# A change to a kernel

A Trainium2 kernel in raw Bass. Each change is traced through the code before it is run; then its result is given, and at the end why.

## The inputs

From the reference program:

~~~python
D_MODEL = 1024
BATCH = 1
SEQ = 256
DEPTH = 4
GRID_W = 64
CTX_LEN = 256
N_MIXERS = 3
N_MLA_LAYERS = (DEPTH + 2) // 3
N_NA_LAYERS = (DEPTH + 1) // 3
N_SWA_LAYERS = DEPTH // 3
D_FF = -(-8 * D_MODEL // (3 * 256)) * 256
NORM_EPS = 1e-6
ROPE_THETA = 10000.0
NEG_INF = -1e30
Q_BLOCK = 128
MLA_HEADS = D_MODEL // 128
MLA_Q_LORA = D_MODEL // 4
MLA_KV_LORA = D_MODEL // 4
MLA_NOPE = 128
MLA_ROPE = 64
MLA_V = 128
NA_HEADS = D_MODEL // 64
NA_HEAD_DIM = 64
NA_WIN_ROWS = 8
NA_WIN_COLS = 16
SWA_HEADS = D_MODEL // 64
SWA_KV_HEADS = SWA_HEADS // 8
SWA_HEAD_DIM = 64
SWA_WINDOW = 128
SWA_BLOCK = 128
kernel_name = "hybrid_mla_na_swa_dit_trunk"
_drawn_inputs = setup_inputs
def setup_inputs(seed: int = 0) -> dict:
    key = jax.random.key(seed)
    keys = iter(jax.random.split(key, 32))
    D = D_MODEL
    def normal(shape, std=1.0):
        return jax.random.normal(next(keys), shape, jnp.float32) * std
    def weight(shape, fan_in, gain=1.0):
        return normal(shape, gain * fan_in ** -0.5)
    def norm_gain(shape):
        return 1.0 + normal(shape, 0.05)
    return {
        "x": normal((BATCH, SEQ, D)),
        "c": normal((BATCH, D)),
        "ctx": normal((BATCH, CTX_LEN, D)),
        "c_ctx": normal((D,)),
        "w_mod": weight((DEPTH, D, 6 * D), D, 0.5),
        "b_mod": normal((DEPTH, 6 * D), 0.02),
        "g_pre_mix": norm_gain((DEPTH, D)),
        "g_post_mix": norm_gain((DEPTH, D)),
        "g_pre_ffn": norm_gain((DEPTH, D)),
        "g_post_ffn": norm_gain((DEPTH, D)),
        "w_ffn_in": weight((DEPTH, D, 2 * D_FF), D),
        "w_ffn_out": weight((DEPTH, D_FF, D), D_FF),
        "mla_w_in": weight((N_MLA_LAYERS, D, MLA_Q_LORA + MLA_KV_LORA + MLA_ROPE), D),
        "mla_g_q": norm_gain((N_MLA_LAYERS, MLA_Q_LORA)),
        "mla_w_uq": weight((N_MLA_LAYERS, MLA_Q_LORA, MLA_HEADS * (MLA_NOPE + MLA_ROPE)), MLA_Q_LORA),
        "mla_g_kv": norm_gain((N_MLA_LAYERS, MLA_KV_LORA)),
        "mla_w_ukv": weight((N_MLA_LAYERS, MLA_KV_LORA, MLA_HEADS * (MLA_NOPE + MLA_V)), MLA_KV_LORA),
        "mla_w_o": weight((N_MLA_LAYERS, MLA_HEADS * MLA_V, D), MLA_HEADS * MLA_V),
        "na_w_qkv": weight((N_NA_LAYERS, D, 3 * NA_HEADS * NA_HEAD_DIM), D),
        "na_rpb": normal((N_NA_LAYERS, NA_HEADS, 2 * NA_WIN_ROWS - 1, 2 * NA_WIN_COLS - 1), 0.1),
        "na_w_o": weight((N_NA_LAYERS, NA_HEADS * NA_HEAD_DIM, D), NA_HEADS * NA_HEAD_DIM),
        "swa_w_qkv": weight((N_SWA_LAYERS, D, (SWA_HEADS + 2 * SWA_KV_HEADS) * SWA_HEAD_DIM), D),
        "swa_sink": normal((N_SWA_LAYERS, SWA_HEADS), 0.5),
        "swa_w_o": weight((N_SWA_LAYERS, SWA_HEADS * SWA_HEAD_DIM, D), SWA_HEADS * SWA_HEAD_DIM),
    }
def setup_inputs(seed=0):
    import zlib
    import numpy as np
    out = dict(_drawn_inputs(seed))
    spreads = {}
    factors = {'mla_g_q': 6.902, 'na_rpb': 8.0, 'swa_sink': 24.796}
    for name, (base, spread) in spreads.items():
        noise = np.random.default_rng([zlib.crc32(name.encode()), seed]).standard_normal(out[name].shape)
        drawn = base * np.exp(spread * noise) if base else spread * noise
        out[name] = jnp.asarray(drawn.astype(out[name].dtype))
    for name, factor in factors.items():
        out[name] = (out[name] * factor).astype(out[name].dtype)
    return out
~~~

## The kernel

This version passes the check below. Parts that the changes do not touch are left out, as marked.

~~~python
import concourse.bass as bass
from concourse import mybir
from contextlib import ExitStack
F32 = mybir.dt.float32
F32R = mybir.dt.float32r
ALU = mybir.AluOpType
ACT = mybir.ActivationFunctionType
AX = mybir.AxisListType
D_MODEL, SEQ, CTX, DEPTH = 1024, 256, 256, 4
TOK = SEQ + CTX
DT = D_MODEL // 128
D_FF = -(-8 * D_MODEL // (3 * 256)) * 256
FT = D_FF // 128
# ... lines 14 to 17 left out
MLA_HEADS, HEADS, HD, KV_HEADS = D_MODEL // 128, D_MODEL // 64, 64, D_MODEL // 64 // 8
WIN_ROWS, WIN_COLS = 8, 16
GRID_ROWS = SEQ // GRID_W
BIAS_ROWS = 2 * GRID_ROWS - 1
BIAS_COLS = 2 * GRID_W - 1
# ... lines 23 to 28 stand in the diff
class Signal:
    def __init__(self, sem, known):
        self.sem, self.known, self.count = sem, known, 0
    def mark(self, label, by=1):
        self.count += by
        self.known[label] = self.count
        return self.sem, by
    def at(self, label):
# ... lines 37 to 46 stand in the diff
    out = []
# ... lines 48 to 82 left out
        for j2 in range(FT):
# ... lines 84 to 92 left out
def trunk(nc, a, out, known):
    ctx = ExitStack()
    with ctx:
# ... lines 96 to 102 left out
        hH, hL = sb("hH", [128, DT, TOK], F32R), sb("hL", [128, DT, TOK], F32R)
        wR = sb("wR", [128, RAW, 1024])
        wH, wL = sb("wH", [128, SPLIT, 1024], F32R), sb("wL", [128, SPLIT, 1024], F32R)
# ... lines 106 to 111 left out
        sq = sb("sq", [128, 2, TOK])
        modrow = sq[:, 1, :]
        tmp = sb("tmp", [128, 2, TOK])
        acc = sb("acc", [128, TOK])
# ... lines 116 to 121 left out
        def at(name, shape, kib, dt=F32):
            return nc.alloc_sbuf_tensor_at(name, shape, dt, offset=base + kib * 1024)
        aH, aL = at("aH", [128, FT, TOK], 0, F32R), at("aL", [128, FT, TOK], 44, F32R)
        q, k = at("q", [128, DT, TOK], 0), at("k", [128, DT, TOK], 16)
        v = at("v", [128, 4, D_MODEL], 32)
        P = at("P", [128, 3, 2, TOK], 48)
        PT = at("PT", [128, 2, 6, 256], 60)
        BM = at("BM", [128, 2, 2, 256], 72)
        kd = at("kd", [128, 2, TOK], 76)
        latH, latL = at("latH", [128, 4, TOK], 48, F32R), at("latL", [128, 4, TOK], 56, F32R)
# ... lines 132 to 138 stand in the diff
        bank = [ctx.enter_context(nc.psum_tensor(f"bank{i}", [128, 512], F32)) for i in range(8)]
        STAT, RB1, RB2, AUX = bank[4], bank[5], bank[6], bank[7]
        table = nc.dram_tensor("bias_table", (HEADS, BIAS_ROWS * BIAS_COLS), F32, kind="Internal").ap()
# ... lines 142 to 146 left out
        loaded = [ctx.enter_context(nc.semaphore(f"loaded{i}")) for i in range(RAW)]
        modloaded = [sig(f"modloaded{i}") for i in range(2)]
# ... lines 149 to 155 stand in the diff
        a_sq, a_h, a_gate, a_exp, a_pt, a_misc = [sig(n) for n in ("a_sq", "a_h", "a_gate", "a_exp", "a_pt", "a_misc")]
        v_copy, v_x, v_h, v_norm, v_step, v_mod = [sig(n) for n in ("v_copy", "v_x", "v_h", "v_norm", "v_step", "v_mod")]
        v_soft, v_ffn = sig("v_soft"), sig("v_ffn")
        g_norm, g_x, g_h, g_soft, g_bias, g_misc = [sig(n) for n in ("g_norm", "g_x", "g_h", "g_soft", "g_bias", "g_misc")]
        chunks = weight_chunks(a)
        first = {}
        for c, (l, what, i, _) in enumerate(chunks):
            first.setdefault((l, what), c)
        load_count, per_slot = [], [0] * RAW
        for c, ch in enumerate(chunks):
            per_slot[c % RAW] += 16 * len(ch[3])
# ... lines 167 to 172 stand in the diff
            frees.append(free)
        for l in range(DEPTH):
            if KIND[l] == MLA:
                for t in range(4):
                    tile((l, "lat", t), (v_copy, (l, "lat", t)))
# ... lines 178 to 180 left out
                        tile((l, "uq", t, part), (v_copy, (l, "uq", t, part)))
                for t in range(4):
                    for part in range(4):
                        tile((l, "ukv", t, part), (v_copy, (l, "ukv", t, part)))
            else:
# ... lines 186 to 192 left out
                else:
                    for t in range(KV_HEADS):
                        tile((l, "kd", t), (v_copy, (l, "kd", t)))
                    tile((l, "vs", 0), (v_copy, (l, "vs", 0)))
# ... lines 197 to 206 stand in the diff
                whole_with[l, what, i] = c
# ... lines 208 to 213 left out
            elif what == "out" and i % 3 == 2:
# ... lines 215 to 220 stand in the diff
            return SEQ if l == DEPTH - 1 else TOK
        def spans(l):
            return [(0, 0, SEQ)] if l == DEPTH - 1 else [(0, 0, SEQ), (1, SEQ, TOK)]
# ... lines 224 to 229 stand in the diff
            rounds = [(l, 1), (l, 2)] + ([(l + 1, 0)] if l < DEPTH - 1 else [])
# ... lines 231 to 234 left out
        @block.sync
# ... lines 236 to 242 stand in the diff
            def load_mod(part):
# ... lines 244 to 288 left out
            for l in range(DEPTH):
# ... lines 290 to 304 left out
                c0, turns = first[l, "in"], 2 * FT // 6
# ... lines 306 to 312 stand in the diff
                for c in range(c0 + 6 * turns, first[l, "out"]):
# ... lines 314 to 316 left out
                with sp.Fori(0, DT // 2) as i:
# ... lines 318 to 324 stand in the diff
                if l < DEPTH - 1:
                    for c in range(c0 + 3 * DT, c0 + 3 * DT + RAW):
                        load_chunk(c)
            for i in range(2):
                sp.wait_ge(*v_copy.at(("out", i, 1)))
                sp.dma_start(out[0, i * 128:i * 128 + 128, :], xrow[:, i, :]).then_inc(*stored.mark(i, 16))
# ... lines 331 to 342 stand in the diff
                if t % 2 in sq_reader:
                    act.wait_ge(*sq_reader[t % 2])
                act.activation(sq[:, t % 2, 0:n], x[:, t, 0:n], ACT.Square).then_inc(*a_sq.mark((key, t)))
# ... lines 346 to 365 left out
            act.wait_ge(*v_copy.at("small"))
# ... lines 367 to 375 stand in the diff
                N = width(l)
# ... lines 377 to 443 left out
                        output(todo[n - 3][1])
# ... lines 445 to 458 stand in the diff
                chunk_phase(l, "o", squares("o"))
                split_hi(first[l, "in"] + AHEAD)
# ... lines 461 to 511 stand in the diff
                pool.tensor_tensor(rstd[:, 0:n], mean[:, 0:n], expo8[:, 0:n], ALU.pow).then_inc(*g_norm.mark(key))
# ... lines 513 to 517 left out
            def add_y(key, n):
                for t in range(1, DT, 2):
                    pool.wait_ge(*v_step.at((key, "gy", t)))
                    pool.tensor_tensor(x[:, t, 0:n], x[:, t, 0:n], y[:, t, 0:n], ALU.add).then_inc(*g_x.mark((key, t)))
            pool.memset(cpad[:, :, :], 0.0).then_inc(*g_misc.mark("cpad"))
# ... lines 523 to 529 stand in the diff
                norm_lo((l, "mix"), TOK)
# ... lines 531 to 539 left out
                if heads(l) == 2:
# ... lines 541 to 549 left out
                    for n, w in enumerate(todo):
# ... lines 551 to 555 left out
                        for qh in range(2 if rt == 2 else 1):
                            cut = slice(0, 512) if rt < 2 else slice(qh * 256, qh * 256 + 256)
                            pool.wait_ge(*v_soft.at((l, "recip", u, 1)))
                            pool.tensor_scalar(P[:, u % 3, 1, cut], P[:, u % 3, 1, cut],
                                               rsum[:, u % 2, 1, qh:qh + 1], None, ALU.mult)\
# ... lines 561 to 577 stand in the diff
        @block.vector
        def _(dve):
# ... lines 580 to 604 left out
                        dve.tensor_copy(hH[:, t - 2, 0:n], y[:, t - 2, 0:n]).then_inc(*v_h.mark((key, "hi", t - 2)))
# ... lines 606 to 626 left out
            def mod_columns(m, r):
                dve.wait_ge(*pe_aux.at((m, r, "modT")))
                src = AUX[:, :].rearrange("p (j i u) -> p i j u", j=4, i=4)[:, :, :, 0:2]
                dst = modT[:, 2 * r:2 * r + 2, :, :].rearrange("p a (b j) s -> p (a b) j s", b=2)
                b = bT[:, m * 48 + r * 16:m * 48 + r * 16 + 16].rearrange("p (i j) -> p i j", j=4)
# ... lines 632 to 641 stand in the diff
                    dve.wait_ge(*v_step.at((rotated[-1], "r3")))
                dve.tensor_tensor(tmp[:, 0, 0:256], AUX[:, 0:256], sin, ALU.mult).then_inc(*v_step.mark((key, "r1")))
# ... lines 644 to 653 left out
            for t in range(DT):
                dve.wait_ge(*pe_aux.at(("x", t)))
# ... lines 656 to 661 stand in the diff
                N = width(l)
                modulate((l, "mix"), TOK)
                j = l // 3
                if KIND[l] == MLA:
                    for t in range(4):
                        copy_tile(lat[:, t, :], (l, "lat", t))
                    copy_tile(kpe[:, :], (l, "pe", 0))
                    dve.wait_ge(*pe_aux.at((l, "latstat", 3)))
                    dve.tensor_scalar(mean[:, :], STAT[:, 0:8], EPS, None, ALU.add).then_inc(*v_norm.mark(((l, "lat"), "mean")))
# ... lines 671 to 685 left out
                        copy_tile(q[:, 2 * t, 0:N], (l, "uq", t, 0), 0, N)
                        copy_tile(q[:, 2 * t + 1, 0:N], (l, "uq", t, 1), 0, N)
                        copy_tile(qpe[:, t, 0:N], (l, "uq", t, 2), 0, N)
                        rotate(qpe[:, t, 0:256], (l, "qpe", t))
                    for t in range(4):
                        copy_tile(k[:, 2 * t, :], (l, "ukv", t, 0))
                        copy_tile(k[:, 2 * t + 1, :], (l, "ukv", t, 1))
                        for half in range(2):
# ... lines 694 to 704 stand in the diff
                            .then_inc(*v_copy.mark((l, "q latents", t)))
                        dve.tensor_copy(q[:, t, 256:512], src[:, 256:512]).then_inc(*v_copy.mark((l, "q", t)))
# ... lines 707 to 710 left out
                else:
# ... lines 712 to 715 left out
                    for t in range(KV_HEADS):
# ... lines 717 to 724 stand in the diff
                todo = units(l)
                bias_units = [w for w in todo if w[2] < 2] if KIND[l] == NA else []
                def maxima(u, g, rt):
                    for hh in range(H):
                        S = bank[(2 * (u % 2) + hh) if H == 2 else u % 2]
# ... lines 730 to 800 left out
                def outputs(what, which):
# ... lines 802 to 810 stand in the diff
                        if t == 0:
                            dve.tensor_copy(acc[:, 0:N], sq[:, 0, 0:N]).then_inc(*v_step.mark((l, what, "acc", 0)))
                        else:
                            dve.wait_ge(*v_step.at((l, what, "acc", t - 1)))
# ... lines 815 to 838 stand in the diff
# ... lines 839 to 842 left out
        def _(pe):
            mm = nc.tensor.matmul
            def three(o, wh, wl, mh, ml, start, stop):
# ... lines 846 to 854 stand in the diff
# ... lines 855 to 879 left out
            def h_ready(key, t):
                if t % 2:
# ... lines 882 to 894 stand in the diff
# ... lines 895 to 933 left out
            norm_x((0, "mix"), TOK)
# ... lines 935 to 953 stand in the diff
                def col_phase(what, n, mH, mL, i=0):
                    c = first[l, what] + i
                    while chunks[c][:2] == (l, what):
# ... lines 957 to 963 stand in the diff
                    col_phase("pe", TOK, hH, hL)
# ... lines 965 to 975 left out
# ... lines 976 to 991 stand in the diff
                            rotation(qpe[:, t - 1, 0:256], (l, "qpe", t - 1), (l, "uq", t - 1, 2))
# ... lines 993 to 1009 stand in the diff
                                    tok = 2 * (part - 2) + tt
# ... lines 1011 to 1017 stand in the diff
                            rotation(qpe[:, 3, 0:256], (l, "qpe", 3), (l, "uq", 3, 2))
                elif KIND[l] == NA:
# ... lines 1020 to 1022 left out
                    for half in range(2):
# ... lines 1024 to 1039 stand in the diff
                            last.then_inc(w_used, 1)
                else:
# ... lines 1042 to 1049 left out
                    for t in range(KV_HEADS):
# ... lines 1051 to 1054 left out
                        else:
# ... lines 1056 to 1069 stand in the diff
                H = heads(l)
# ... lines 1071 to 1148 left out
                norm_y(l, "o", N)
# ... lines 1150 to 1172 stand in the diff
            for t in range(DT):
                pe.wait_ge(*x_ready((DEPTH, "mix"), t))
            for i in range(2):
                for half in range(2):
                    for b in range(4):
# ... lines 1178 to 1184 stand in the diff
    c[:, C_ID:C_ID + 128] = np.eye(128)
# ... lines 1186 to 1222 left out
    known = {}
# ... lines 1224 to 1231 left out
~~~

## The check

Each version is built for the chip and then run in the instruction-level simulator with its race detector on. The run must end, and the outputs must be finite and agree with the reference within bounds. A version can fail by a data race, a semaphore race, a deadlock, NaN or inf, wrong values, a read of memory that it has not written, or a refusal by the build. The simulator fills memory that was never written with NaN and refuses most reads of bytes that still belong to an earlier tile. The race detector takes semaphore waits and drains, with what follows from them, as order. Queue order serves between TensorE's matmuls and transposes, except in the row-tile case below; on another engine it does not order a compute instruction's write after an earlier compute instruction's read, whatever the distance. It also counts as data races, when nothing orders them, two engines on one PSUM bank and 32-partition quadrant, reads included; two matmuls from different row tiles of one tiling mode into one bank and quadrant; and two Pool instructions in which different Q7 cores both read or both write the same 16 partitions, the cores being counted from each operand's start partition. A wait on an engine's compute instruction covers its earlier compute instructions. Most reads of SBUF or PSUM bytes last written under another tensor's name are refused, padding included.

## Change 1, to the kernel above

~~~diff
--- before.py
+++ after.py
@@ -23,6 +23,9 @@
 MLA, NA, SWA = 0, 1, 2
 KIND = [i % 3 for i in range(DEPTH)]
 RAW, SPLIT, AHEAD = 3, 3, 2
+PAIRS = 6
+TURNS = (FT - 2) // PAIRS
+PEELED = FT - TURNS * PAIRS
 MODS = 6 * D_MODEL // 2048
 C_ID, C_ROT, C_COS, C_SIN, C_NAM, C_SWAM = 0, 128, 256, 512, 768, 832
 C_ONE, C_PD, C_PL, C_EXP, C_FLIP, C_END = 1088, 1216, 1217, 1218, 1226, 1354
@@ -37,10 +40,16 @@
         return self.sem, self.value(label)
     def value(self, label):
         return self.known.get(label, 1)
-    def here(self, label):
-        self.known[label] = self.count
-    def looped(self, n):
-        self.count += n
+    def paced(self, i, label, step):
+        first, later = self.value(label), self.value(label[:-1] + (label[-1] + step,))
+        return self.sem, i * (later - first) + first
+    def repeated(self, start, turns, step):
+        body = self.count - start
+        for label, count in list(self.known.items()):
+            if start < count <= self.count:
+                for i in range(1, turns):
+                    self.known[label[:-1] + (label[-1] + i * step,)] = count + i * body
+        self.count = start + turns * body
 def weight_chunks(w):
     def cols(m, c0, n=128, k0=0, kt=DT):
         return m[k0 * 128:(k0 + kt) * 128, c0:c0 + n].rearrange("(k p) n -> p k n", p=128)
@@ -132,7 +141,6 @@
         lat = at("lat", [128, 4, TOK], 64)
         qpe = at("qpe", [128, 4, TOK], 76)
         kpe = at("kpe", [128, TOK], 84)
-        qpe0 = lat
         xrow = at("xrow", [128, 4, D_MODEL], 0)
         grow, brow, srow = at("grow", [128, 128], 16), at("brow", [96, 2, 128], 17), at("srow", [24, 128], 18)
         zero = at("zero", [HEADS, BIAS_ROWS * BIAS_COLS], 20)
@@ -149,7 +157,8 @@
         biasloaded = [sig(f"biasloaded{i}") for i in range(2)]
         inputs_in, rows_in, sink_in = sig("inputs_in"), sig("rows_in"), sig("sink_in")
         table_st, stored = sig("table_st"), sig("stored")
-        w_hi, w_lo, w_used = [ctx.enter_context(nc.semaphore(n)) for n in ("w_hi", "w_lo", "w_used")]
+        w_hi, w_used = [ctx.enter_context(nc.semaphore(n)) for n in ("w_hi", "w_used")]
+        w_lo = [ctx.enter_context(nc.semaphore(f"w_lo{i}")) for i in range(SPLIT)]
         tile_done = sig("tile_done")
         pe_aux = sig("pe_aux")
         pe_s, pe_t, pe_o, pe_mod = sig("pe_s"), sig("pe_t"), sig("pe_o"), sig("pe_mod")
@@ -167,6 +176,14 @@
             load_count.append(per_slot[c % RAW])
         after_norm = [first[l, what] for l in range(DEPTH) for what in (("lat" if KIND[l] == MLA else "q"), "in")]
         size = [sum(s[0] * s[3] for s, _ in ch[3]) for ch in chunks]
+        def lo_of(c, i=0, step=0):
+            return w_lo[c % SPLIT], i * (step // SPLIT) + (c // SPLIT + 1)
+        def split_lo(engine, here, c, i=0, step=0):
+            if c < len(chunks) and here == (c % SPLIT == SPLIT - 1):
+                engine.wait_ge(w_hi, i * step + (c + 1))
+                engine.tensor_tensor(wL[:, c % SPLIT, 0:size[c]], wR[:, c % RAW, 0:size[c]],
+                                     wH[:, c % SPLIT, 0:size[c]].bitcast(F32), ALU.subtract)\
+                    .then_inc(w_lo[c % SPLIT], 1)
         tiles, frees = [], []
         def tile(key, *free):
             tiles.append(key)
@@ -197,10 +214,14 @@
             for t in range(DT):
                 tile((l, "o", t), (v_copy, (l, "o", t)), (a_sq, (l, "o", t)))
             for j in range(2 * FT):
-                tile((l, "in", j), (v_ffn, (l, "a", j // 2)))
+                tile((l, "in", j), (v_ffn, (l, "hi", j // 2)))
             for t in range(DT):
                 tile((l, "out", t), (v_copy, (l, "out", t)), (a_sq, (l, "out", t)))
         number = {key: g for g, key in enumerate(tiles)}
+        place = [(g - key[2] + key[2] % 2 if key[1] == "out" else g) % 4 for g, key in enumerate(tiles)]
+        prior = [max([p for p in range(g) if place[p] == place[g]], default=None) for g in range(len(tiles))]
+        def psum(key):
+            return bank[place[number[key]]]
         whole_with = {}
         for c, (l, what, i, _) in enumerate(chunks):
             if what in ("lat", "pe", "q", "k", "kd", "vs", "o", "in"):
@@ -215,6 +236,12 @@
                 whole_with[l, what, i // 3] = c
         def whole(key):
             return (w_used, whole_with[key] + 1) if key in whole_with else tile_done.at(key)
+        splits_at = {}
+        for c, (l, what, i, _) in enumerate(chunks):
+            key = ((l, what, i, 0) if what in ("uq", "ukv") else (l, what, i // 3) if what == "out" else
+                   (l, what, 4 * (i // 4)) if what == "v" else (l, what, i))
+            if what != "in" and c not in after_norm:
+                splits_at.setdefault(key, []).append(c)
         def x_ready(key, t):
             return g_x.at((key, t)) if t % 2 and key != (0, "mix") else v_x.at((key, t))
         def width(l):
@@ -224,6 +251,8 @@
         def units(l):
             nrt = 2 if l == DEPTH - 1 else 3
             return [(g * nrt + rt, g, rt) for g in range(DT) for rt in range(nrt)]
+        def out_turns(l):
+            return DT // 2 - 1 - (l == DEPTH - 1)
         def heads(l):
             return 1 if KIND[l] == MLA else 2
         def modparts(l):
@@ -236,7 +265,7 @@
         def _(sp):
             def load_chunk(c):
                 if c >= RAW:
-                    sp.wait_ge(w_lo, c - RAW + 1)
+                    sp.wait_ge(*lo_of(c - RAW))
                 for (kt, stride, c0, n), src in chunks[c][3]:
                     dst = wR[:, c % RAW, 0:kt * stride].rearrange("p (k n) -> p k n", k=kt)[:, :, c0:c0 + n]
                     sp.dma_start(dst, src).then_inc(loaded[c % RAW], 16)
@@ -306,7 +335,7 @@
                 w_in = a["w_ffn_in"][l].rearrange("(k p) n -> p k n", p=128)
                 with sp.Fori(0, turns) as i:
                     for b in range(6):
-                        sp.wait_ge(w_lo, i * 6 + (c0 + b - RAW + 1))
+                        sp.wait_ge(*lo_of(c0 + b - RAW, i, 6))
                         slot = wR[:, (c0 + b) % RAW, :].rearrange("p (k n) -> p k n", k=DT)
                         src = w_in[:, :, bass.ds(i * 384 + ((b % 2) * D_FF + (b // 2) * 128), 128)]
                         sp.dma_start(slot, src).then_inc(loaded[(c0 + b) % RAW], 16)
@@ -318,7 +347,7 @@
                     for b in range(6):
                         kg = b % 3
                         kt = min(8, FT - 8 * kg)
-                        sp.wait_ge(w_lo, i * 6 + (c0 + b - RAW + 1))
+                        sp.wait_ge(*lo_of(c0 + b - RAW, i, 6))
                         slot = wR[:, (c0 + b) % RAW, 0:kt * 128].rearrange("p (k n) -> p k n", k=kt)
                         src = w_out[:, 8 * kg:8 * kg + kt, bass.ds(i * 256 + (b // 3) * 128, 128)]
                         sp.dma_start(slot, src).then_inc(loaded[(c0 + b) % RAW], 16)
@@ -331,12 +360,12 @@
             sp.wait_ge(*stored.at(1))
         @block.scalar
         def _(act):
-            def split_hi(c):
+            def split_hi(c, i=0, step=0):
                 if c >= len(chunks):
                     return
-                act.wait_ge(loaded[c % RAW], load_count[c])
+                act.wait_ge(loaded[c % RAW], i * (step // RAW * 16) + load_count[c])
                 if c >= SPLIT:
-                    act.wait_ge(w_used, c - SPLIT + 1)
+                    act.wait_ge(w_used, i * step + (c - SPLIT + 1))
                 act.activation(wH[:, c % SPLIT, 0:size[c]], wR[:, c % RAW, 0:size[c]], ACT.Copy).then_inc(w_hi, 1)
             def norm_squares(key, t, n):
                 act.wait_ge(*x_ready(key, t))
@@ -367,9 +396,8 @@
             act.wait_ge(*g_misc.at("cpad"))
             for s in range(2):
                 act.activation(cpad[:, :, s], sT[:, 8 + 8 * s:16 + 8 * s], ACT.Silu).then_inc(*a_misc.mark(("c", s)))
-            for c in range(AHEAD):
+            for c in range(AHEAD + 1):
                 split_hi(c)
-            split_hi(AHEAD)
             for t in range(DT):
                 norm_squares((0, "mix"), t, TOK)
             for l in range(DEPTH):
@@ -445,14 +473,12 @@
                 sq_reader[1] = pe_aux.at(modparts(l)[-1][:2] + ("modT",))
                 def squares(what):
                     def after(t):
-                        act.wait_ge(*whole((l, what, t)))
                         if t >= 2:
                             act.wait_ge(*v_step.at((l, what, "acc", t - 2)))
                         elif sq_reader.get(t % 2):
                             act.wait_ge(*sq_reader[t % 2])
-                        g = number[l, what, t]
                         act.wait_ge(*v_copy.at((l, what, t)))
-                        act.activation(sq[:, t % 2, 0:N], bank[g % 4][:, 0:N], ACT.Square)\
+                        act.activation(sq[:, t % 2, 0:N], psum((l, what, t))[:, 0:N], ACT.Square)\
                             .then_inc(*a_sq.mark((l, what, t)))
                         sq_reader[t % 2] = v_step.at((l, what, "acc", t))
                     return after
@@ -461,51 +487,54 @@
                 for t in range(DT):
                     norm_squares((l, "ffn"), t, N)
                 norm_h((l, "ffn"), 1, N, spans(l))
-                c0, g0, turns = first[l, "in"], number[l, "in", 0], 2 * FT // 6
-                a_gate.here((l, "gate0"))
-                ffn0 = v_ffn.value((l, "in0"))
-                def pair(c, j, dst, i):
-                    for b in range(2):
-                        cc = c + b + AHEAD
-                        if cc < len(chunks) and cc - AHEAD not in after_norm:
-                            n_in_slot = load_count[cc]
-                            act.wait_ge(loaded[cc % RAW], i * 32 + n_in_slot)
-                            act.wait_ge(w_used, i * 6 + (cc - SPLIT + 1))
-                            act.activation(wH[:, cc % SPLIT, 0:size[cc]], wR[:, cc % RAW, 0:size[cc]], ACT.Copy)\
-                                .then_inc(w_hi, 1)
-                    act.wait_ge(w_used, i * 6 + (c0 + 2 * j + 1))
-                    if j >= 2 or i is not ZERO:
-                        act.wait_ge(v_ffn.sem, i * 6 + (ffn0 + 2 * j - 2))
-                    act.activation(tmp[:, j % 2, 0:N], bank[(g0 + 2 * j) % 4][:, 0:N], ACT.Silu).then_inc(a_gate.sem, 1)
-                    act.wait_ge(v_ffn.sem, i * 6 + (ffn0 + 2 * j + 1))
-                    act.wait_ge(v_ffn.sem, ffn0 + 1)
-                    act.activation(dst, sq[:, j % 2, 0:N], ACT.Copy).then_inc(a_gate.sem, 1)
-                for j in range(FT):
-                    pair(c0 + 2 * j, j, aH[:, j, 0:N], ZERO)
-                a_gate.looped(2 * FT)
+                def gates(j0, n, i=0):
+                    for j in range(j0, j0 + n):
+                        c = first[l, "in"] + 2 * j
+                        for b in range(2):
+                            if c + b not in after_norm:
+                                split_hi(c + b + AHEAD, i, 2 * n)
+                        act.wait_ge(w_used, i * (2 * n) + (c + 1))
+                        if j >= 2:
+                            act.wait_ge(*v_ffn.paced(i, (l, "hi", j - 2), n))
+                        act.activation(tmp[:, j % 2, 0:N], psum((l, "in", 2 * j))[:, 0:N], ACT.Silu)\
+                            .then_inc(*a_gate.mark((l, "silu", j)))
+                gates(0, PEELED)
+                start = a_gate.count
+                with act.Fori(0, TURNS) as i:
+                    gates(PEELED, PAIRS, i)
+                a_gate.repeated(start, TURNS, PAIRS)
                 sq_reader[0] = v_ffn.at((l, "lo", FT - 2))
                 sq_reader[1] = v_ffn.at((l, "lo", FT - 1))
-                for t in range(DT):
-                    for kg in range(3):
-                        split_hi(first[l, "out"] + 3 * t + kg + AHEAD)
-                    squares("out")(t)
+                def out_squares(t0, n, i=0):
+                    for t in range(t0, t0 + n):
+                        for kg in range(3):
+                            split_hi(first[l, "out"] + 3 * t + kg + AHEAD, i, 3 * n)
+                        if t0 == 0:
+                            squares("out")(t)
+                        else:
+                            act.wait_ge(*v_step.paced(i, (l, "out", "acc", t - 2), n))
+                            act.wait_ge(*v_copy.paced(i, (l, "out", t), n))
+                            act.activation(sq[:, t % 2, 0:N], psum((l, "out", t))[:, 0:N], ACT.Square)\
+                                .then_inc(*a_sq.mark((l, "out", t)))
+                out_squares(0, 2)
+                start = a_sq.count
+                with act.Fori(0, out_turns(l)) as i:
+                    out_squares(2, 2, i)
+                a_sq.repeated(start, out_turns(l), 2)
+                for t in range(2 + 2 * out_turns(l), DT, 2):
+                    out_squares(t, 2)
+                sq_reader[0], sq_reader[1] = [v_step.at((l, "out", "acc", DT - 2 + b)) for b in range(2)]
                 if l < DEPTH - 1:
                     split_hi(first[l, "out"] + 3 * DT + AHEAD)
                     for t in range(DT):
                         norm_squares((l + 1, "mix"), t, TOK)
         @block.gpsimd
         def _(pool):
-            def split_lo(c):
-                if c >= len(chunks):
-                    return
-                pool.wait_ge(w_hi, c + 1)
-                pool.tensor_tensor(wL[:, c % SPLIT, 0:size[c]], wR[:, c % RAW, 0:size[c]],
-                                   wH[:, c % SPLIT, 0:size[c]].bitcast(F32), ALU.subtract).then_inc(w_lo, 1)
             def chunk_phase(l, what):
                 c = first[l, what]
                 while c < len(chunks) and chunks[c][:2] == (l, what):
                     if c not in after_norm:
-                        split_lo(c + AHEAD)
+                        split_lo(pool, False, c + AHEAD)
                     c += 1
             def power(key, n=4):
                 pool.wait_ge(*v_norm.at((key, "mean")))
@@ -523,7 +552,7 @@
             pool.memset(zero[:, :], 0.0).then_inc(*g_misc.mark("zero"))
             expo8 = cst[:, C_EXP:C_EXP + 8]
             for c in range(AHEAD + 1):
-                split_lo(c)
+                split_lo(pool, False, c)
             power((0, "mix"))
             for l in range(DEPTH):
                 N = width(l)
@@ -561,17 +590,26 @@
                                 .then_inc(*g_soft.mark((l, u, 1, qh)))
                 chunk_phase(l, "o")
                 power((l, "post", "o"))
-                split_lo(first[l, "in"] + AHEAD)
+                split_lo(pool, False, first[l, "in"] + AHEAD)
                 add_y((l, "ffn"), N)
                 power((l, "ffn"))
                 norm_lo((l, "ffn"), N)
-                c0 = first[l, "in"]
-                n_chunks = 2 * FT + 3 * DT
-                turns = (n_chunks - AHEAD - 6) // 6 if l < DEPTH - 1 else (n_chunks - AHEAD - 6) // 6
-                for c in range(c0 + AHEAD + 1, c0 + n_chunks + AHEAD):
-                    split_lo(c)
+                c = first[l, "in"]
+                for c in range(c + 1, c + 2 * PEELED):
+                    split_lo(pool, False, c + AHEAD)
+                with pool.Fori(0, TURNS) as i:
+                    for b in range(2 * PAIRS):
+                        split_lo(pool, False, c + 1 + b + AHEAD, i, 2 * PAIRS)
+                c = first[l, "out"]
+                for c in range(c, c + 6):
+                    split_lo(pool, False, c + AHEAD)
+                with pool.Fori(0, out_turns(l)) as i:
+                    for b in range(6):
+                        split_lo(pool, False, c + 1 + b + AHEAD, i, 6)
+                for c in range(c + 1 + 6 * out_turns(l), first[l, "out"] + 3 * DT):
+                    split_lo(pool, False, c + AHEAD)
                 power((l, "post", "out"))
-                split_lo(c0 + n_chunks + AHEAD)
+                split_lo(pool, False, first[l, "out"] + 3 * DT + AHEAD)
                 add_y((l + 1, "mix"), N)
                 if l < DEPTH - 1:
                     power((l + 1, "mix"))
@@ -632,10 +670,14 @@
                 dve.tensor_tensor(dst, src, b.unsqueeze(3).broadcast_to([128, 4, 4, 2]), ALU.add)\
                     .then_inc(*v_mod.mark((m, r)))
                 dve.wait_ge(*v_mod.at((m, r)))
-            def copy_tile(dst, key, n0=0, n1=512, m=128):
-                g = number[key]
+            def ahead(key):
+                c = splits_at.get(key)
+                for cc in c or ():
+                    split_lo(dve, True, cc + AHEAD)
+            def copy_tile(dst, key, n0=0, n1=512):
+                ahead(key)
                 dve.wait_ge(*whole(key))
-                dve.tensor_copy(dst, bank[g % 4][0:m, n0:n1]).then_inc(*v_copy.mark(key))
+                dve.tensor_copy(dst, psum(key)[:, n0:n1]).then_inc(*v_copy.mark(key))
             def rotate(tl, key):
                 dve.wait_ge(*pe_aux.at((key, "rot")))
                 if rotated:
@@ -656,6 +698,7 @@
                 dve.tensor_copy(x[:, t, :], bank[1 + t % 3][:, :]).then_inc(*v_x.mark(((0, "mix"), t)))
             mod_rows(0, 0)
             mod_columns(0, 0)
+            split_lo(dve, True, AHEAD)
             coef_a(0, 0)
             dve.wait_ge(*v_mod.at((0, "A", 0)))
             for l in range(DEPTH):
@@ -694,11 +737,12 @@
                             key = (l, "ukv", t, 2 + half)
                             dve.wait_ge(*whole(key))
                             dve.tensor_copy(v[:, 2 * half:2 * half + 2, t * 256:t * 256 + 256],
-                                            bank[number[key] % 4][:, :].rearrange("p (a n) -> p a n", a=2))\
+                                            psum(key)[:, :].rearrange("p (a n) -> p a n", a=2))\
                                 .then_inc(*v_copy.mark(key))
                 elif KIND[l] == NA:
                     for t in range(DT):
-                        src = bank[number[l, "q", t] % 4]
+                        src = psum((l, "q", t))
+                        ahead((l, "q", t))
                         dve.wait_ge(*whole((l, "q", t)))
                         back = bass.AP(q, t * TOK + 127, [[DT * TOK, 128], [128, 2], [-1, 128]])
                         dve.tensor_copy(back, src[:, 0:256].rearrange("p (b n) -> p b n", b=2))\
@@ -717,8 +761,9 @@
                         copy_tile(kd[:, t, :], (l, "kd", t))
                         rotate(kd[:, t, 0:256], (l, "kd", t))
                     key = (l, "vs", 0)
+                    ahead(key)
                     dve.wait_ge(*whole(key))
-                    dve.tensor_copy(v[:, :, 0:128], bank[number[key] % 4][:, :].rearrange("p (a n) -> p a n", a=4))\
+                    dve.tensor_copy(v[:, :, 0:128], psum(key)[:, :].rearrange("p (a n) -> p a n", a=4))\
                         .then_inc(*v_copy.mark(key))
                 H = heads(l)
                 scale = float(NOPE + ROPE) ** -0.5 if KIND[l] == MLA else float(HD) ** -0.5
@@ -802,9 +847,10 @@
                     for t in range(DT):
                         if t == 0:
                             dve.wait_ge(*pe_mod.at(parts[-1]))
+                        ahead((l, what, t))
                         dve.wait_ge(*whole((l, what, t)))
                         for s, t0, t1 in spans(l):
-                            dve.tensor_scalar(y[:, t, t0:t1], bank[number[l, what, t] % 4][:, t0:t1],
+                            dve.tensor_scalar(y[:, t, t0:t1], psum((l, what, t))[:, t0:t1],
                                               coefG[:, which, t, s:s + 1], None, ALU.mult)\
                                 .then_inc(*v_copy.mark((l, what, t)))
                         dve.wait_ge(*a_sq.at((l, what, t)))
@@ -815,24 +861,38 @@
                             dve.tensor_tensor(acc[:, 0:N], acc[:, 0:N], sq[:, t % 2, 0:N], ALU.add)\
                                 .then_inc(*v_step.mark((l, what, "acc", t)))
                 outputs("o", 0)
+                split_lo(dve, True, first[l, "in"] + AHEAD)
                 residual((l, "ffn"), (l, "post", "o"), N)
                 modulate((l, "ffn"), N)
                 if l < DEPTH - 1:
                     coef_a(0, l + 1)
                     dve.wait_ge(*v_mod.at((l + 1, "A", 0)))
-                gate0, c0, g0 = a_gate.value((l, "gate0")), first[l, "in"], number[l, "in", 0]
-                v_ffn.here((l, "in0"))
-                for j2 in range(FT):
-                    dve.wait_ge(w_used, c0 + 2 * j2 + 2)
-                    dve.wait_ge(a_gate.sem, gate0 + 2 * j2 + 1)
-                    if j2 >= 2:
-                        dve.wait_ge(*v_ffn.at((l, "lo", j2 - 2)))
-                    dve.tensor_tensor(sq[:, j2 % 2, 0:N], bank[(g0 + 2 * j2 + 1) % 4][:, 0:N], tmp[:, j2 % 2, 0:N],
-                                      ALU.mult).then_inc(*v_ffn.mark((l, "a", j2)))
-                    dve.wait_ge(a_gate.sem, gate0 + 2 * j2 + 2)
-                    dve.tensor_tensor(aL[:, j2, 0:N], sq[:, j2 % 2, 0:N], aH[:, j2, 0:N].bitcast(F32), ALU.subtract)\
-                        .then_inc(*v_ffn.mark((l, "lo", j2)))
+                def products(j0, n, i=0):
+                    for j in range(j0, j0 + n):
+                        c = first[l, "in"] + 2 * j
+                        for b in range(2):
+                            if c + b not in after_norm:
+                                split_lo(dve, True, c + b + AHEAD, i, 2 * n)
+                        up = psum((l, "in", 2 * j + 1))[:, 0:N]
+                        inner = [p[:, :, :].rearrange("p t n -> p (t n)")[:, bass.ds(i * (n * TOK) + j * TOK, N)]
+                                 for p in (aH, aL)]
+                        dve.wait_ge(w_used, i * (2 * n) + (c + 2))
+                        dve.wait_ge(*a_gate.paced(i, (l, "silu", j), n))
+                        if j >= 2:
+                            dve.wait_ge(*v_ffn.paced(i, (l, "lo", j - 2), n))
+                        dve.tensor_tensor(sq[:, j % 2, 0:N], up, tmp[:, j % 2, 0:N], ALU.mult)\
+                            .then_inc(*v_ffn.mark((l, "a", j)))
+                        dve.tensor_tensor(inner[0], up, tmp[:, j % 2, 0:N], ALU.mult).then_inc(*v_ffn.mark((l, "hi", j)))
+                        dve.wait_ge(*v_ffn.paced(i, (l, "hi", j), n))
+                        dve.tensor_tensor(inner[1], sq[:, j % 2, 0:N], inner[0].bitcast(F32), ALU.subtract)\
+                            .then_inc(*v_ffn.mark((l, "lo", j)))
+                products(0, PEELED)
+                start = v_ffn.count
+                with dve.Fori(0, TURNS) as i:
+                    products(PEELED, PAIRS, i)
+                v_ffn.repeated(start, TURNS, PAIRS)
                 outputs("out", 1)
+                split_lo(dve, True, first[l, "out"] + 3 * DT + AHEAD)
                 residual((l + 1, "mix"), (l, "post", "out"), N)
             for i in range(2):
                 for half in range(2):
@@ -846,9 +906,10 @@
                 mm(o, wh, mh, start=start, stop=False)
                 mm(o, wh, ml, start=False, stop=False)
                 return mm(o, wl, mh, start=False, stop=stop)
-            def free_bank(g):
-                if g >= 4:
-                    for s, label in frees[g - 4]:
+            def free_bank(key):
+                p = prior[number[key]]
+                if p is not None:
+                    for s, label in frees[p]:
                         pe.wait_ge(*s.at(label))
             def slot(c, kt, n):
                 return [w[:, c % SPLIT, 0:kt * n].rearrange("p (k n) -> p k n", k=kt) for w in (wH, wL)]
@@ -882,13 +943,15 @@
                     pe.wait_ge(*v_h.at((key, "lo", t)))
                 else:
                     pe.wait_ge(*g_h.at((key, t)))
-            def column_tile(c, key, n, mH, mL):
-                g = number[key]
-                free_bank(g)
-                pe.wait_ge(w_lo, c + 1)
+            def column_tile(c, key, n, mH, mL, i=0, step=0):
+                if step:
+                    pe.wait_ge(*v_ffn.paced(i, frees[prior[number[key]]][0][1], step // 2))
+                else:
+                    free_bank(key)
+                pe.wait_ge(*lo_of(c, i, step))
                 wh, wl = slot(c, DT, 128)
                 for kt in range(DT):
-                    last = three(bank[g % 4][:, 0:n], wh[:, kt, :], wl[:, kt, :], mH[:, kt, 0:n], mL[:, kt, 0:n],
+                    last = three(psum(key)[:, 0:n], wh[:, kt, :], wl[:, kt, :], mH[:, kt, 0:n], mL[:, kt, 0:n],
                                  kt == 0, kt == DT - 1)
                 last.then_inc(w_used, 1)
             def mod_product(part):
@@ -935,19 +998,17 @@
             for l in range(DEPTH):
                 N = width(l)
                 key = (l, "mix")
-                def done(c, ins):
-                    pass
                 def first_two(what, n, ready):
-                    c, g = first[l, what], number[l, what, 0]
+                    c = first[l, what]
                     for i in range(2):
-                        free_bank(g + i)
+                        free_bank((l, what, i))
                     w = [slot(c + i, DT, 128) for i in range(2)]
                     for kt in range(DT):
                         ready(kt)
                         for i in range(2):
                             if kt == 0:
-                                pe.wait_ge(w_lo, c + i + 1)
-                            last = three(bank[(g + i) % 4][:, 0:n], w[i][0][:, kt, :], w[i][1][:, kt, :],
+                                pe.wait_ge(*lo_of(c + i))
+                            last = three(psum((l, what, i))[:, 0:n], w[i][0][:, kt, :], w[i][1][:, kt, :],
                                          hH[:, kt, 0:n], hL[:, kt, 0:n], kt == 0, kt == DT - 1)
                             if kt == DT - 1:
                                 last.then_inc(w_used, 1)
@@ -957,7 +1018,8 @@
                         column_tile(c, (l, what, i), n, mH, mL)
                         c += 1
                         i += 1
-                ready = lambda kt: h_ready(key, kt)
+                def ready(kt):
+                    h_ready(key, kt)
                 if KIND[l] == MLA:
                     first_two("lat", TOK, ready)
                     col_phase("lat", TOK, hH, hL, 2)
@@ -976,16 +1038,15 @@
                     for t in range(4):
                         c = first[l, "uq"] + t
                         wh, wl = slot(c, 2, 384)
-                        pe.wait_ge(w_lo, c + 1)
+                        pe.wait_ge(*lo_of(c))
                         if t == 0:
                             pe.wait_ge(*v_h.at((l, "latlo", 1)))
                         for part in range(3):
                             tk = (l, "uq", t, part)
-                            g = number[tk]
-                            free_bank(g)
+                            free_bank(tk)
                             for kt in range(2):
                                 s = [w[:, kt, part * 128:part * 128 + 128] for w in (wh, wl)]
-                                last = three(bank[g % 4][:, 0:N], s[0], s[1], latH[:, kt, 0:N], latL[:, kt, 0:N],
+                                last = three(psum(tk)[:, 0:N], s[0], s[1], latH[:, kt, 0:N], latL[:, kt, 0:N],
                                              kt == 0, kt == 1)
                             last.then_inc(*(tile_done.mark(tk) if part < 2 else (w_used, 1)))
                         if t > 0:
@@ -993,17 +1054,16 @@
                     for t in range(4):
                         c = first[l, "ukv"] + t
                         wh, wl = slot(c, 2, 512)
-                        pe.wait_ge(w_lo, c + 1)
+                        pe.wait_ge(*lo_of(c))
                         if t == 0:
                             pe.wait_ge(*v_h.at((l, "latlo", 3)))
                         for part in range(4):
                             tk = (l, "ukv", t, part)
-                            g = number[tk]
-                            free_bank(g)
+                            free_bank(tk)
                             if part < 2:
                                 for kt in range(2):
                                     s = [w[:, kt, part * 256:part * 256 + 128] for w in (wh, wl)]
-                                    last = three(bank[g % 4][:, :], s[0], s[1], latH[:, 2 + kt, :], latL[:, 2 + kt, :],
+                                    last = three(psum(tk)[:, :], s[0], s[1], latH[:, 2 + kt, :], latL[:, 2 + kt, :],
                                                  kt == 0, kt == 1)
                             else:
                                 for tt in range(2):
@@ -1011,7 +1071,7 @@
                                     for kt in range(2):
                                         m = [w[:, kt, :].rearrange("p (h n) -> p h n", h=2)[:, :, 128:256] for w in (wh, wl)]
                                         cut = slice(tok * 128, tok * 128 + 128)
-                                        last = three(bank[g % 4][:, tt * 256:tt * 256 + 256], latH[:, 2 + kt, cut],
+                                        last = three(psum(tk)[:, tt * 256:tt * 256 + 256], latH[:, 2 + kt, cut],
                                                      latL[:, 2 + kt, cut], m[0], m[1], kt == 0, kt == 1)
                             last.then_inc(*(tile_done.mark(tk) if part < 3 else (w_used, 1)))
                         if t == 0:
@@ -1024,16 +1084,15 @@
                         for kk in range(4):
                             c = first[l, "v"] + half * 4 + kk
                             wh, wl = slot(c, 2, 512)
-                            pe.wait_ge(w_lo, c + 1)
+                            pe.wait_ge(*lo_of(c))
                             for tok in range(4):
                                 tk = (l, "v", half * 4 + tok)
-                                g = number[tk]
                                 if kk == 0:
-                                    free_bank(g)
+                                    free_bank(tk)
                                 cut = slice(tok * 128, tok * 128 + 128)
                                 for k2 in range(2):
                                     kt = 2 * kk + k2
-                                    last = three(bank[g % 4][:, :], hH[:, kt, cut], hL[:, kt, cut], wh[:, k2, :],
+                                    last = three(psum(tk)[:, :], hH[:, kt, cut], hL[:, kt, cut], wh[:, k2, :],
                                                  wl[:, k2, :], kt == 0, kt == DT - 1)
                                 if kk == 3 and tok < 3:
                                     last.then_inc(*tile_done.mark(tk))
@@ -1056,14 +1115,13 @@
                             rotation(kd[:, 0, 0:256], (l, "kd", 0), (l, "kd", 0))
                     c = first[l, "vs"]
                     tk = (l, "vs", 0)
-                    g = number[tk]
                     wh, wl = slot(c, DT, 128)
-                    pe.wait_ge(w_lo, c + 1)
-                    free_bank(g)
+                    pe.wait_ge(*lo_of(c))
+                    free_bank(tk)
                     for tok in range(4):
                         cut = slice(tok * 128, tok * 128 + 128)
                         for kt in range(DT):
-                            last = three(bank[g % 4][:, cut], hH[:, kt, cut], hL[:, kt, cut], wh[:, kt, :], wl[:, kt, :],
+                            last = three(psum(tk)[:, cut], hH[:, kt, cut], hL[:, kt, cut], wh[:, kt, :], wl[:, kt, :],
                                          kt == 0, kt == DT - 1)
                     last.then_inc(w_used, 1)
                     rotation(kd[:, 1, 0:256], (l, "kd", 1), (l, "kd", 1))
@@ -1150,23 +1208,35 @@
                 norm_x((l, "ffn"), N)
                 fk = (l, "ffn")
                 first_two("in", N, lambda kt: h_ready(fk, kt))
-                for j in range(2, 2 * FT):
+                for j in range(2, 2 * PEELED):
                     column_tile(first[l, "in"] + j, (l, "in", j), N, hH, hL)
-                for t in range(DT):
-                    g = number[l, "out", t]
-                    free_bank(g)
-                    for kg in range(3):
-                        c = first[l, "out"] + 3 * t + kg
-                        kn = min(8, FT - 8 * kg)
-                        wh, wl = slot(c, kn, 128)
-                        pe.wait_ge(w_lo, c + 1)
-                        if t == 0:
-                            pe.wait_ge(*v_ffn.at((l, "lo", 8 * kg + kn - 1)))
-                        for kt in range(kn):
-                            kk = 8 * kg + kt
-                            last = three(bank[g % 4][:, 0:N], wh[:, kt, :], wl[:, kt, :], aH[:, kk, 0:N], aL[:, kk, 0:N],
-                                         kk == 0, kk == FT - 1)
-                        last.then_inc(w_used, 1)
+                with pe.Fori(0, TURNS) as i:
+                    for j in range(2 * PEELED, 2 * PEELED + 2 * PAIRS):
+                        column_tile(first[l, "in"] + j, (l, "in", j), N, hH, hL, i, 2 * PAIRS)
+                def out_tiles(t0, n, i=0):
+                    for t in range(t0, t0 + n):
+                        if t < 2:
+                            free_bank((l, "out", t))
+                        else:
+                            for s in (v_copy, a_sq):
+                                pe.wait_ge(*s.paced(i, (l, "out", t - 2), n))
+                        for kg in range(3):
+                            c = first[l, "out"] + 3 * t + kg
+                            kn = min(8, FT - 8 * kg)
+                            wh, wl = slot(c, kn, 128)
+                            pe.wait_ge(*lo_of(c, i, 3 * n))
+                            if t == 0:
+                                pe.wait_ge(*v_ffn.at((l, "lo", 8 * kg + kn - 1)))
+                            for kt in range(kn):
+                                kk = 8 * kg + kt
+                                last = three(psum((l, "out", t))[:, 0:N], wh[:, kt, :], wl[:, kt, :],
+                                             aH[:, kk, 0:N], aL[:, kk, 0:N], kk == 0, kk == FT - 1)
+                            last.then_inc(w_used, 1)
+                out_tiles(0, 2)
+                with pe.Fori(0, out_turns(l)) as i:
+                    out_tiles(2, 2, i)
+                for t in range(2 + 2 * out_turns(l), DT, 2):
+                    out_tiles(t, 2)
                 norm_y(l, "out", N)
                 if l < DEPTH - 1:
                     norm_x((l + 1, "mix"), TOK)
@@ -1178,7 +1248,6 @@
                         last = nc.tensor.transpose(bank[2 * i + half][:, b * 128:b * 128 + 128],
                                                    x[:, 4 * half + b, i * 128:i * 128 + 128], ident)
                     last.then_inc(*pe_aux.mark(("out", i, half)))
-ZERO = 0
 def tables():
     import numpy as np
     c = np.zeros((128, C_END), np.float32)
~~~

### Trace

1. Hunks in order.
- Constants: FT = 2816/128 = 22, PAIRS 6, TURNS 20//6 = 3, PEELED 22-18 = 4.
- `Signal`: `here`/`looped` go; `paced` and `repeated` come.
- `qpe0` alias removed.
- `w_lo` becomes three semaphores, one per slot of `wL`.
- `lo_of` and a shared `split_lo`: DVE takes chunks with c % 3 == 2, Pool the others.
- "in" tiles are freed by `(l, "hi", j // 2)`; `place`, `prior`, `psum` give "out" tiles two alternating banks.
- `splits_at`, `out_turns` added.
- SP waits `lo_of`.
- ACT: `split_hi` takes i and step; `squares` drops the `whole` wait; `gates` in Fori, without the copy into `aH`; "out" squares in Fori.
- Pool: split loops in Fori.
- DVE: `ahead`, products in Fori, an added "hi" product writing `aH`.
- PE: `free_bank(key)`, Fori for "in" and "out" tiles.
- `done`, `ZERO` removed.

2. Does `repeated` give the right numbers? DVE marks "a", "hi", "lo" per pair, so hi j = base + 3j + 2. After four peeled pairs start = base+12, body = 18. Pair 4's hi is base+14; i=1 records hi 10 = base+32, i=2 hi 16 = base+50. The formula agrees. The final count is base+12+54 = base+66 = 3·22. On a later build the stale entries for pairs 10 to 21 exceed `self.count` when the filter `start < count <= self.count` is applied, so they are not multiplied. Labels in range all end in an integer. The scheme needs one `known` per signal; the constructor call is left out.

3. `paced` on `v_ffn`, (l,"hi",2), step 6: base+8, plus 18i. In trip 2 this is base+44 = hi 14. PE's tile 8 has prior tile 4, whose free label is hi 2; tile 32 in trip 2 has prior 28, hi 14. This matches. `a_gate` has one mark per pair: silu 4 and silu 10 differ by 6, as trips require. While labels are first gathered, `later` may be the default 1, which makes a negative multiplier in that preliminary build; the printed lines show no check on that value.

4. Slots: is `lo_of` exact? c=7 is slot 1, its third split, 7//3+1 = 3. Steps 12 and 6 add 4 and 2 per trip, both right. Each `w_lo` has one incrementing engine, so no wait can be met by a mixture.

5. Is each chunk split exactly once? Pool: 0..2 at the start, DVE `split_lo(dve, True, AHEAD)` takes 2. For "in", Pool's `range(c + 1, c + 2 * PEELED)` goes over in+3..in+9, leaving c = in+7; the loop covers in+10..in+21, then through in+45, which is out 0 and out 1. The six peeled ones cover out 2..7, the loop 8..13 per trip. For l<3 three trips reach 25; for l=3 two trips reach 19, then `range` 18..23 goes over 20..23 and drops 24, 25 by `c < len(chunks)`. DVE's `products` skips only in+0 and goes up to in+45; `ahead` for out t goes over 3t+2..3t+4, from 2 to 25. The explicit calls give in+2 and the next layer's chunk 2. Nothing is doubled.

6. Sizes inside a loop are those of trip 0. In chunks are 1024; out 0 and 1 are 8·128 = 1024. Out index 8 is kg 2 with 768, and 14, 20 are kg 2 too. Indices 24, 25 use the sizes of 12, 13, 1024; the next layer's first two column chunks of 8·128 are 1024. ACT's load count adds 64 or 32 per trip, right if those chunks use one DMA each; the list in `weight_chunks` is left out, though SP's loops issue one for "in" and "out".

7. Buffer reuse. `split_hi(c)` waits `w_used >= c-2`; PE used c-3 only after `lo_of(c-3)`, so the split reader of wH is finished. A split into `wL` waits `w_hi >= c+1`, which follows that ACT wait. SP overwrites wR slot c after `lo_of(c-RAW)`, and that split followed the ACT read. The per-slot wait no longer covers every earlier chunk, but every PE consumer printed waits for its own c.

8. Can DVE's new split work close a cycle? At `ahead` for chunk c it needs w_hi of c+2, hence w_used >= c: chunk c-1 used, already so when its tile was copied. NA "v": at tile 0 it goes over c+2..c+5 and splits c+2 and c+5 before copying. The last needs chunk c+2 used; all four v banks were freed by k copies, and the earlier split in the same list supplies the `lo` of c+2. It progresses. At v tile 4 the first four copies are done. MLA: for t < 3 `rotate(qpe t)` needs PE past uq t+1, whose split came at the chunk before uq t, and the bank of its part 2 was freed by uq t part 1, copied before the rotation; `rotate(qpe 3)` needs PE past ukv 0, whose split came at uq 2, and the bank of its part 3 was freed by uq 3 part 2, copied before the rotation. SWA: rotation of kd 1 follows "vs", split at kd 0. All open.

9. FFN pair j: ACT needs chunk 2j used for split 2j+3; tile 2j needs hi j-2, which DVE has passed, and `lo` of 2j, split at pair j-1. Out t: split 3t+4 needs chunk 3t+1 used, whose `lo` was made at t-1 and whose bank was freed by tile t-2. ACT's square t-1 needs v_copy t-1 and, for t≥3, acc t-3, which DVE makes earlier. No cycle in the last trip either: pair 21 splits out 0 and 1.

10. Banks. With g0 the number of out 0, places are g0, g0+1, g0, g0+1..., the shift being `key[2] % 2`. Out t≥2 waits v_copy and a_sq of t-2, as `frees` lists. The next layer's tiles at places g0+2, g0+3 have in tiles as prior, freed by hi. Free by "hi" covers the "a" read earlier on DVE, and the ACT silu read because DVE waited for it. ACT reads an out bank only after `v_copy.at`, which also supplies the lost `whole` order. DVE reads `up` while ACT reads another bank.

11. DVE hazards. "a" writes sq[j%2] after lo j-2; silu rewrites tmp after hi j-2, the later of both reads. "lo" waits hi j, covering "a" too. `aH` now has DVE as writer: offset j·512 + i·3072 gives, for i=2, j=9, tile 21; the last element is under 22·512. Its overlays q, k, v were read by PE before the w_used count waited on. Operands: PSUM with SBUF, then two SBUF tensors at partition 0; legal. The Trainium skill warns that a same-engine read after write needs a semaphore; the hi wait is one.

12. Out squares: acc t-2 and v_copy t advance evenly, one acc mark per tile and one copy mark per span. For l=3 tiles 6, 7 are unrolled with i=0. `a_sq` body is 2, so out 4..7 get right counts. Afterwards `sq_reader` names acc 6 and acc 7, the last readers.

13. Values: hi and "a" compute the same product, hi rounded to F32R, lo the remainder, as before.

14. Weighing: no fault found. The riskiest new access is DVE's dynamic write of `aH`, closed by the v_ffn lo waits PE makes before out 0. Remaining doubt lies in left-out lines (DMA counts, removed names) and the preliminary build. The forecast is a pass.

Verdict before the run: it passes the check (chance of passing: 80 in 100).

### Result

The version passed the check.

## Why change 1 passed

A near version deadlocked:

~~~text
DeadlockException: Deadlock detected!
simulate(): machine quiescent with 61 timeline(s) still parked — deadlock:
  core 0 I-1085: parked on SemWait { wait: SyncWait { sync_type: semaphore, id: 102, ant_name: Some("loaded2"), wait_mode: sem_ge_imm, wait_value: Some(80), wait_reg: None }, receive_overhead_ns: 4 }
  core 0 I-114: parked on SemWait { wait: SyncWait { sync_type: semaphore, id: 116, ant_name: Some("w_lo2"), wait_mode: sem_ge_imm, wait_value: Some(1), wait_reg: None }, receive_overhead_ns: 0 }
[cut]
~~~

From that version to this one:

~~~diff
--- before.py
+++ after.py
@@ -699,4 +699,5 @@
             mod_rows(0, 0)
             mod_columns(0, 0)
+            split_lo(dve, True, AHEAD)
             coef_a(0, 0)
             dve.wait_ge(*v_mod.at((0, "A", 0)))
~~~

The place most easily broken is the hand-over of `wL` slot 2. The guard `here == (c % SPLIT == SPLIT - 1)` makes Pool's opening loop `for c in range(AHEAD + 1)` split chunks 0 and 1 only: for c = 2 it compares False with True and issues nothing. DVE's later calls all add AHEAD to a chunk index, so the first `ahead` gives chunk 2 only if chunk 0 is listed in `splits_at`, and `c not in after_norm` excludes it. The single source of chunk 2's low part is therefore `split_lo(dve, True, AHEAD)` before `coef_a(0, 0)`.

The near version lacks exactly that line. Its message shows a wait for `w_lo2` to reach 1, which is `lo_of(2)`: 2 // 3 + 1 = 1. That wait is made by PE for chunk 2 and by SP before it reloads slot 2 with chunk 5; which one I-114 is, the message does not say. The wait for `loaded2` at 80 is likely ACT's `split_hi(5)`, starved because SP never issues that load. The deciding rule comes from the code: each slot's count needs one split per chunk. With the line present, every chunk has exactly one splitter.

On a chip. No chip run of this version is shown, and a pass in the simulator leaves that open.

The trace in hindsight. The forecast was right. Step 5 decided it: it named `split_lo(dve, True, AHEAD)` as chunk 2's split and counted the rest. One phrase there is wrong: "Pool: 0..2 at the start"; the guard drops c = 2, so Pool splits 0 and 1 only, which is why the DVE line is indispensable. The trace did not say that its absence would deadlock. The recounts of steps 2, 4, 6, 8, 9, 10 and 12 hold. Steps 2 and 6 leaned on left-out lines, the `Signal` constructor calls and the DMA counts in `weight_chunks`. The pass settles those doubts, and step 3's about default values in the preliminary build, for the checker. Step 14 ranked the dynamic `aH` write riskiest; the near run shows that the opening split was at least as fragile.

To carry over. When work on a ring of slots is divided between two engines by an index guard, list which engine handles each of the first chunks, before the steady look-ahead begins, and find the one call that makes each.
